# A change to a kernel

A Trainium2 kernel in Tile for eight cores. Each change is traced through the code before it is run; then its result is given, and at the end why.

## The inputs

From the reference program:

~~~python
D_MODEL = 1024
BATCH = 1
SEQ = 256
DEPTH = 1
D_MIX = 2 * D_MODEL
D_SSD = D_MIX // 2
D_SC = D_MIX - D_SSD
SSD_HEADDIM = 64
SSD_HEADS = D_SSD // SSD_HEADDIM
SSD_GROUPS = 4
SSD_HPG = SSD_HEADS // SSD_GROUPS
SSD_STATE = 128
SSD_CONV = 4
D_XBC = D_SSD + 2 * SSD_GROUPS * SSD_STATE
CHUNK = 128
SC_GROUPS = 16
SC_CONV = 3
N_META = 16
META_PAD = CHUNK - N_META
IN_COLS = D_SSD + D_XBC + SSD_HEADS + 3 * D_SC
N_EXPERT_GROUPS = 4
EXPERTS_PER_GROUP = 4
N_EXPERTS = N_EXPERT_GROUPS * EXPERTS_PER_GROUP
TOP_K = 2
D_EXPERT = 512
EPS = 1e-6
kernel_name = "hymba_ssd_shortconv_hier_moe_block"
_drawn_inputs = setup_float32
def setup_float32(seed: int = 0) -> dict:
    key = jax.random.key(0)
    ks = jax.random.split(key, 24)
    f32 = jnp.float32
    nrm = lambda k, shp, s: (jax.random.normal(k, shp, f32) * s)
    dt0 = jnp.exp(jax.random.uniform(ks[6], (DEPTH, SSD_HEADS), f32, np.log(1e-3), np.log(1e-1)))
    return {
        "x": jax.random.normal(ks[0], (BATCH, SEQ, D_MODEL), f32),
        "meta_tokens": nrm(ks[1], (N_META, D_MODEL), 1.0),
        "norm_mix": 1.0 + nrm(ks[2], (DEPTH, D_MODEL), 0.02),
        "w_in": nrm(ks[3], (DEPTH, D_MODEL, IN_COLS), D_MODEL ** -0.5),
        "ssd_conv_w": nrm(ks[4], (DEPTH, SSD_CONV, D_XBC), SSD_CONV ** -0.5),
        "ssd_conv_b": nrm(ks[5], (DEPTH, D_XBC), 0.02),
        "dt_bias": dt0 + jnp.log(-jnp.expm1(-dt0)),
        "A_log": jnp.log(jax.random.uniform(ks[7], (DEPTH, SSD_HEADS), f32, 1.0, 16.0)),
        "D_skip": 1.0 + nrm(ks[8], (DEPTH, SSD_HEADS), 0.1),
        "ssd_norm": 1.0 + nrm(ks[9], (DEPTH, D_SSD), 0.02),
        "sc_conv_w": nrm(ks[10], (DEPTH, SC_CONV, D_SC), SC_CONV ** -0.5),
        "sc_norm": 1.0 + nrm(ks[11], (DEPTH, D_SC), 0.02),
        "w_out": nrm(ks[12], (DEPTH, D_MIX, D_MODEL), D_MIX ** -0.5),
        "norm_ffn": 1.0 + nrm(ks[13], (DEPTH, D_MODEL), 0.02),
        "router_group_w": nrm(ks[14], (DEPTH, D_MODEL, N_EXPERT_GROUPS), D_MODEL ** -0.5),
        "router_group_b": nrm(ks[15], (DEPTH, N_EXPERT_GROUPS), 0.01),
        "router_expert_w": nrm(ks[16], (DEPTH, D_MODEL, N_EXPERTS), D_MODEL ** -0.5),
        "router_expert_b": nrm(ks[17], (DEPTH, N_EXPERTS), 0.01),
        "expert_w_gate": nrm(ks[18], (DEPTH, N_EXPERTS, D_MODEL, D_EXPERT), D_MODEL ** -0.5),
        "expert_w_up": nrm(ks[19], (DEPTH, N_EXPERTS, D_MODEL, D_EXPERT), D_MODEL ** -0.5),
        "expert_w_down": nrm(ks[20], (DEPTH, N_EXPERTS, D_EXPERT, D_MODEL), D_EXPERT ** -0.5),
        "norm_final": 1.0 + nrm(ks[21], (D_MODEL,), 0.02),
    }
def setup_float32(seed=0):
    import zlib
    import numpy as np
    out = dict(_drawn_inputs(seed))
    spreads = {}
    factors = {'ssd_conv_b': 2.734,
     'ssd_norm': 2.791,
     'sc_norm': 4.348,
     'norm_ffn': 3.066,
     'router_group_b': 64.0,
     'router_expert_b': 6.744,
     'norm_final': 7.586}
    for name, (base, spread) in spreads.items():
        noise = np.random.default_rng([zlib.crc32(name.encode()), seed]).standard_normal(out[name].shape)
        drawn = base * np.exp(spread * noise) if base else spread * noise
        out[name] = __import__('jax').numpy.asarray(drawn.astype(out[name].dtype))
    for name, factor in factors.items():
        out[name] = (out[name] * factor).astype(out[name].dtype)
    return out
def setup_inputs():
    return {k: jnp.asarray(v).astype(jnp.bfloat16) for k, v in setup_float32(0).items()}
~~~

## The kernel

This version passes the check below. Parts that the changes do not touch are left out, as marked.

~~~python
import numpy as np
import ml_dtypes
import concourse.bass as bass
from concourse import mybir
F32 = mybir.dt.float32
BF = mybir.dt.bfloat16
I32 = mybir.dt.int32
AF = mybir.ActivationFunctionType
OP = mybir.AluOpType
AX = mybir.AxisListType
EPS = 1e-6
DEPTH = 4
def input_shard_spec():
    e = (None, ("core_a", "core_b", "hbm"), None, None)
    return {"expert_w_gate": e, "expert_w_up": e, "expert_w_down": e}
def _consts():
    p = np.arange(128)
    ident = np.eye(128, dtype=np.float32)
    triu = (p[:, None] <= p[None, :]).astype(np.float32)
    iota1 = np.broadcast_to(np.arange(1, 65, dtype=np.float32), (128, 64))
    kmask = np.zeros((128, 3, 2), np.float32)
    kmask[:16, 0] = 0.125
# ... lines 23 to 26 left out
    lim = np.where(p[:, None] <= p[None, :], 0.0, -1e30)
# ... lines 28 to 34 left out
def kernel(tc, ins, outs):
    nc = tc.nc
    V, S, G, T, SP = nc.vector, nc.scalar, nc.gpsimd, nc.tensor, nc.sync
# ... lines 38 to 47 left out
    ):
        _n = [0]
        def ps(shape, dt=F32):
            _n[0] += 1
            return pp.tile(shape, dt, name=f"ps{_n[0]}", tag="ps")
        def st(shape, dt, name):
            return sb.tile(shape, dt, name=name)
        wk = st([128, 512], BF, "wk")
        V.memset(wk[:], 0.0)
        wkp = pw.tile([128, 512], F32, name="wkp")
        def keep_warm(n):
            for _ in range(n):
                T.matmul(wkp[:], wk[:, 0:128], wk[:], start=True, stop=True)
        keep_warm(5)
        pid = nc.partition_id([mybir.EngineType.SP, mybir.EngineType.Pool, mybir.EngineType.DVE])
        grp = pid // 2
        xin, w_in = ins["x"], ins["w_in"]
        xn = st([128, 2, 1024], BF, "xn")
        mt = st([16, 1024], BF, "mt")
        nm = st([8, 128], BF, "nm")
        cf = st([128, 262], F32, "cf")
        cb = st([128, 704], BF, "cb")
        onesf = st([128, 128], F32, "onesf")
        V.memset(onesf[:], 1.0)
        mhalf = st([128, 8], F32, "mhalf")
        V.memset(mhalf[:], -0.5)
        ssq = st([128, 3], F32, "ssq")
        V.memset(ssq[:], 1.0)
        warm = st([128, 1], F32, "warm")
        S.dma_start(out=cb[:, 0:128], in_=cb_dram[:, 0:128])
        S.dma_start(out=nm[:], in_=ins["norm_mix"][0].rearrange("(r c) -> r c", c=128))
# ... lines 79 to 81 left out
        S.dma_start(out=mt[:], in_=ins["meta_tokens"][:, :])
        S.dma_start(out=cf[:], in_=cf_dram[:, :])
        S.dma_start(out=cb[:, 128:704], in_=cb_dram[:, 128:704])
        wz = st([128, 8, 130], BF, "wz")
        wB, wC, wX, wc, wh, wb = (st([128, 8, 128], BF, "w" + c) for c in ("B", "C", "X", "c", "h", "b"))
        def wcol(off, n):
            return w_in[0, :, bass.ds(off, n)].rearrange("(k p) c -> p k c", p=128)
        SP.dma_start(out=wz[:, :, 0:128], in_=wcol(pid * 128, 128))
# ... lines 90 to 95 left out
        SP.dma_start(out=wb[:], in_=wcol(3088 + pid * 128, 128))
        def bc(ap, n):
            return ap.partition_broadcast(n)
        prow = st([26, 128], BF, "prow")
        S.dma_start(out=prow[18:26, :], in_=ins["norm_ffn"][0].rearrange("(r c) -> r c", c=128))
# ... lines 101 to 106 left out
        G.dma_start(out=dtb[:], in_=bc(ins["dt_bias"][0, bass.ds(pid * 2, 2)], 128))
        G.dma_start(out=alog[:], in_=bc(ins["A_log"][0, bass.ds(pid * 2, 2)], 128))
# ... lines 109 to 111 left out
        G.dma_start(out=prow[15:18, :], in_=ins["sc_conv_w"][0, :, bass.ds(pid * 128, 128)])
        G.dma_start(out=dsk[:], in_=bc(ins["D_skip"][0, bass.ds(pid * 2, 2)], 128))
        G.dma_start(out=gsc[:], in_=bc(ins["sc_norm"][0, bass.ds(pid * 128, 128)], 128))
        G.dma_start(out=gss[:], in_=bc(ins["ssd_norm"][0, bass.ds(pid * 128, 128)], 128))
        xo = st([32, 1024], BF, "xo")
        wr = st([128, 8, 20], BF, "wr")
        rbias = st([32, 20], BF, "rbias")
        gfin = st([32, 1024], BF, "gfin")
# ... lines 120 to 122 left out
        def load(o, i):
            ins_ = SP.dma_start(out=o, in_=i).ins
            if len(stream) >= DEPTH:
                tc.add_manual_dep(
                    ins_, stream[-DEPTH],
                    mybir.DependencyInfo(mybir.DependencyClass.Sync, mybir.DependencyReason.DATA),
                    reason="bounded queue of weight loads",
                )
            stream.append(ins_.name)
        def load_wo(lo, hi):
            for k in range(lo, hi):
                load(wo[:, k, :], wov[:, k, :])
# ... lines 135 to 153 left out
        identf, triu, iota1 = cf[:, 0:128], cf[:, 128:256], cb[:, 640:704]
        kmask = cf[:, 256:262].rearrange("p (a b) -> p a b", b=2)
        ident, striu, onesb, lim = cb[:, 0:128], cb[:, 128:256], cb[:, 256:384], cb[:, 384:512]
# ... lines 157 to 159 left out
        U = st([128, 2, 1024], BF, "U")
# ... lines 161 to 164 left out
            replica_groups=[list(range(8))],
            shared_outs=[r0[:], r1[:], U[:], cw_all[:], r3[0][:], r3[1][:], r4[:]],
            sems=7,
        ) as cc:
            sems = cc.sems
            junk = st([128, 1024], BF, "junk")
            junk2 = junk
            gmp = ps([128, 8], BF)
            T.transpose(gmp[:], nm[:], ident[0:8, 0:8])
            gm = st([128, 8], F32, "gm")
            V.tensor_copy(gm[:], gmp[:])
            V.scalar_tensor_tensor(
                out=junk2[0:16, :], in0=mt[:], scalar=1.0, in1=mt[:], op0=OP.mult, op1=OP.mult,
                accum_out=ssq[0:16, 0:1],
            )
            S.activation(junk, xn[:, 0, :], AF.Square, accum_out=ssq[:, 1:2])
            uh = st([128, 8, 272], BF, "uh")
            ul = st([128, 8, 272], BF, "ul")
            mg = st([128, 8, 16], F32, "mg")
            for k0 in (0, 2, 4, 6):
                tp = ps([128, 2, 256], BF)
                for b in range(2):
                    for k in range(2):
                        T.transpose(
                            tp[:, k, b * 128 : b * 128 + 128], xn[:, b, (k0 + k) * 128 : (k0 + k) * 128 + 128], ident,
                        )
                for k in range(2):
                    S.activation(uh[:, k0 + k, 16:272], tp[:, k, :], AF.Copy, scale=gm[:, k0 + k : k0 + k + 1])
                for k in range(2):
                    V.scalar_tensor_tensor(
                        out=ul[:, k0 + k, 16:272], in0=tp[:, k, :], scalar=gm[:, k0 + k : k0 + k + 1],
                        in1=uh[:, k0 + k, 16:272], op0=OP.mult, op1=OP.subtract,
                    )
            mp = ps([128, 8, 16], BF)
            for k in range(8):
                T.transpose(mp[:, k, :], mt[:, k * 128 : k * 128 + 128], ident[0:16, 0:16])
            V.tensor_tensor(out=mg[:], in0=mp[:], in1=gm[:, 0:8].unsqueeze(2).to_broadcast([128, 8, 16]), op=OP.mult)
            V.tensor_copy(uh[:, :, 0:16], mg[:])
            V.tensor_tensor(out=ul[:, :, 0:16], in0=mg[:], in1=uh[:, :, 0:16], op=OP.subtract)
            S.activation(junk, xn[:, 1, :], AF.Square, accum_out=ssq[:, 2:3])
            rr = st([128, 3], F32, "rr")
            rh = st([128, 3], F32, "rh")
            V.tensor_scalar(out=ssq[:], in0=ssq[:], scalar1=1.0 / 1024, scalar2=EPS, op0=OP.mult, op1=OP.add)
            G.tensor_tensor(out=rr[:], in0=ssq[:], in1=mhalf[:, 0:3], op=OP.pow)
            G.tensor_scalar(out=rh[:], in0=rr[:], scalar1=0.5, scalar2=None, op0=OP.mult)
            zP = [ps([128, 130]) for _ in range(2)]
            for k in range(8):
                for b in range(2):
                    for i, u in enumerate((uh, ul)):
                        T.matmul(
                            zP[b][:], u[:, k, 16 + b * 128 : 144 + b * 128], wz[:, k, :],
                            start=(k == 0 and i == 0), stop=(k == 7 and i == 1),
                        )
            dtm = ps([128, 2])
            for k in range(8):
                for i, u in enumerate((uh, ul)):
                    T.matmul(
                        dtm[:], u[:, k, 0:128], wz[:, k, 128:130],
                        start=(k == 0 and i == 0), stop=(k == 7 and i == 1),
                    )
            pcp = ps([128, 26], BF)
# ... lines 226 to 237 left out
            sct = [pc[:, 15 + j : 16 + j] for j in range(3)]
            def proj(w):
                p = ps([128, 272])
                for k in range(8):
                    for i, u in enumerate((uh, ul)):
                        T.matmul(p[:], w[:, k, :], u[:, k, :], start=(k == 0 and i == 0), stop=(k == 7 and i == 1))
                return p
# ... lines 245 to 252 left out
            rb2 = st([128, 272], F32, "rb2")
            def conv_scale(i, p):
                V.tensor_tensor(out=v[i][:, 3:275], in0=p[:], in1=rb[:], op=OP.mult)
            def conv_first(i):
                V.tensor_scalar(out=acc[i][:], in0=v[i][:, 3:275], scalar1=taps[i][3], scalar2=cbi[i], op0=OP.mult, op1=OP.add)
            def conv_tap(i, j):
                V.scalar_tensor_tensor(
                    out=acc[i][:], in0=v[i][:, j : j + 272], scalar=taps[i][j], in1=acc[i][:], op0=OP.mult, op1=OP.add,
                )
            def conv_tanh(i):
                S.activation(th[i][:], acc[i][:], AF.Tanh, scale=0.5)
            def silu2(i):
                V.scalar_tensor_tensor(out=xbc[i][:], in0=th[i][:], scalar=1.0, in1=acc[i][:], op0=OP.add, op1=OP.mult)
            dtv = st([128, 3, 2], F32, "dtv")
# ... lines 267 to 281 left out
            V.scalar_tensor_tensor(out=sp1[:], in0=dtv[:], scalar=-1.0, in1=dtv[:], op0=OP.mult, op1=OP.min)
            S.activation(sp1[:], sp1[:], AF.Exp)
            S.activation(rb[:], rbp[:], AF.Copy)
            for b in range(2):
                S.activation(zt[:, b, :], zP[b][:, 0:128], AF.Tanh, scale=rh[:, 1 + b : 2 + b])
            S.activation(sp2[:], sp1[:], AF.Ln, bias=1.0)
            for b in range(2):
                S.activation(zs[:, b, :], zP[b][:, 0:128], AF.Copy, scale=rh[:, 1 + b : 2 + b])
            S.activation(warm[:], onesf[:, 0:1], AF.Exp)
            G.tensor_tensor(out=rb2[:], in0=rb[:], in1=rb[:], op=OP.mult)
            G.tensor_tensor(out=sz[:], in0=zt[:], in1=zs[:], op=OP.mult)
            G.tensor_tensor(out=sz[:], in0=sz[:], in1=zs[:], op=OP.add)
            D2 = st([128, 2], F32, "D2")
            G.tensor_scalar(out=D2[:], in0=dsk[:], scalar1=0.5, scalar2=None, op0=OP.mult)
            pB = proj(wB)
            pC = proj(wC)
            conv_scale(0, pB)
            V.scalar_tensor_tensor(out=dtk[:], in0=dtv[:], scalar=0.0, in1=sp2[:], op0=OP.max, op1=OP.add)
            conv_first(0)
            V.tensor_tensor(out=dtk[:], in0=dtk[:], in1=kmask, op=OP.mult)
            conv_tap(0, 2)
            V.tensor_tensor(out=dA[:], in0=dtk[:], in1=negA[:].unsqueeze(1).to_broadcast([128, 3, 2]), op=OP.mult)
            conv_tap(0, 1)
            conv_tap(0, 0)
            conv_tanh(0)
            cs = ps([128, 12])
            dA6 = dA[:].rearrange("p a b -> p (a b)")
            T.matmul(cs[:, 0:6], triu, dA6, start=True, stop=True)
            T.matmul(cs[:, 6:12], onesf[:], dA6, start=True, stop=True)
            ar = ps([128, 2, 256])
            ard = ps([128, 2, 256])
            for dst in (ar, ard):
                for h in range(2):
                    for kt in (1, 2):
                        sl = slice((kt - 1) * 128, kt * 128)
                        T.matmul(
                            dst[:, h, sl], dA[:, kt, h : h + 1].to_broadcast([128, 128]), triu,
                            start=True, stop=(dst is ar),
                        )
                        if dst is ard:
                            T.matmul(dst[:, h, sl], ident, lim, start=False, stop=True)
            pX = proj(wX)
            ncs = st([128, 12], F32, "ncs")
            dd = st([128, 3, 2], F32, "dd")
            de = st([128, 2], F32, "de")
            conv_scale(1, pC)
            V.tensor_scalar(out=ncs[:], in0=cs[:], scalar1=-1.0, scalar2=None, op0=OP.mult)
            conv_first(1)
            V.tensor_tensor(out=dd[:].rearrange("p a b -> p (a b)"), in0=ncs[:, 0:6], in1=ncs[:, 6:12], op=OP.subtract)
            conv_tap(1, 2)
            V.tensor_tensor(out=de[:], in0=dd[:, 0, :], in1=ncs[:, 8:10], op=OP.subtract)
            conv_tap(1, 1)
            silu2(0)
            conv_tap(1, 0)
            L = st([128, 2, 640], F32, "L")
            def decay(h):
                S.activation(L[:, h, 0:128], ard[:, h, 0:128], AF.Exp, bias=ncs[:, 2 + h : 3 + h])
                S.activation(L[:, h, 128:256], ar[:, h, 128:256], AF.Exp, bias=dd[:, 1, h : h + 1])
                S.activation(L[:, h, 256:384], ard[:, h, 128:256], AF.Exp, bias=ncs[:, 4 + h : 5 + h])
                S.activation(L[:, h, 384:512], ar[:, h, 0:128], AF.Exp, bias=dd[:, 0, h : h + 1])
                S.activation(L[:, h, 512:640], ar[:, h, 128:256], AF.Exp, bias=de[:, h : h + 1])
            decay(0)
            conv_tanh(1)
            pcc = proj(wc)
            vc = st([128, 272], F32, "vc")
            conv_scale(2, pX)
            conv_first(2)
            silu2(1)
            conv_tap(2, 2)
            V.tensor_tensor(out=vc[:], in0=pcc[:], in1=rb2[:], op=OP.mult)
            conv_tap(2, 1)
            conv_tap(2, 0)
            decay(1)
            conv_tanh(2)
            cb1 = ps([128, 384])
            cb2 = ps([128, 256])
            T.matmul(cb1[:, 0:256], B2[:, 16:144], C2[:, 16:272], start=True, stop=True)
            T.matmul(cb1[:, 256:384], B2[:, 144:272], C2[:, 144:272], start=True, stop=True)
            T.matmul(cb2[:], B2[:, 0:128], C2[:, 16:272], start=True, stop=True)
            phh = proj(wh)
            M = st([128, 2, 640], F32, "M")
            V.tensor_tensor(out=M[:, :, 0:384], in0=cb1[:].unsqueeze(1).to_broadcast([128, 2, 384]), in1=L[:, :, 0:384], op=OP.mult)
            silu2(2)
            V.tensor_tensor(out=M[:, :, 384:640], in0=cb2[:].unsqueeze(1).to_broadcast([128, 2, 256]), in1=L[:, :, 384:640], op=OP.mult)
            xtp = ps([128, 3, 128])
            for kt, c0 in enumerate((0, 16, 144)):
                T.transpose(xtp[:, kt, :], X2[:, c0 : c0 + 128], identf)
            xdt = st([128, 3, 128], F32, "xdt")
            xD = st([128, 2, 128], F32, "xD")
            for h in range(2):
                hs = slice(h * 64, h * 64 + 64)
                S.activation(xD[:, :, hs], xtp[:, 1:3, hs], AF.Copy, scale=D2[:, h : h + 1])
                for kt in range(3):
                    S.activation(xdt[:, kt, hs], xtp[:, kt, hs], AF.Copy, scale=dtk[:, kt, h : h + 1])
            bP = ps([128, 2, 128])
            for b in range(2):
                for k in range(8):
                    for i, u in enumerate((uh, ul)):
                        T.matmul(
                            bP[:, b, :], u[:, k, 16 + b * 128 : 144 + b * 128], wb[:, k, :],
                            start=(k == 0 and i == 0), stop=(k == 7 and i == 1),
                        )
            V.tensor_tensor(out=vc[:], in0=vc[:], in1=phh[:], op=OP.mult)
            sv = st([128, 256], F32, "sv")
            V.tensor_scalar(out=sv[:], in0=vc[:, 16:272], scalar1=sct[2], scalar2=None, op0=OP.mult)
            for j in (1, 0):
                V.scalar_tensor_tensor(out=sv[:], in0=vc[:, 14 + j : 270 + j], scalar=sct[j], in1=sv[:], op0=OP.mult, op1=OP.add)
            bs = st([128, 2, 128], F32, "bs")
            for b in range(2):
                S.activation(bs[:, b, :], bP[:, b, :], AF.Copy, scale=rr[:, 1 + b : 2 + b])
            yp = ps([128, 2, 128])
            for qt in range(2):
                T.matmul(yp[:, qt, :], identf, xD[:, qt, :], start=(qt == 0), stop=False, skip_group_check=True)
            for h in range(2):
                for qt, blks in enumerate((((0, 1), (384, 0)), ((128, 1), (256, 2), (512, 0)))):
                    for i, (o, kt) in enumerate(blks):
                        T.matmul(
                            yp[:, qt, h * 64 : h * 64 + 64], M[:, h, o : o + 128], xdt[:, kt, h * 64 : h * 64 + 64],
                            start=False, stop=(i == len(blks) - 1), skip_group_check=True,
                        )
            svp = ps([128, 2, 128])
            for b in range(2):
                T.transpose(svp[:, b, :], sv[:, b * 128 : b * 128 + 128], identf)
            y1 = st([128, 2, 128], F32, "y1")
            s1 = st([128, 2, 129], F32, "s1")
            V.tensor_tensor(out=y1[:], in0=yp[:], in1=sz[:], op=OP.mult)
            for b in range(2):
                S.activation(junk[:, 0:128], y1[:, b, :], AF.Square, accum_out=s1[:, b, 128:129])
            V.tensor_tensor(out=s1[:, :, 0:128], in0=y1[:], in1=gss[:].unsqueeze(1).to_broadcast([128, 2, 128]), op=OP.mult)
            n1 = cc.remote_dma_broadcast_einops(r1[:], s1[:], remote_sem=sems[1], rearrange="R (S a) b f -> S (b a) R f", sizes={"a": 16})
            cc.wait_inc(sems[1], n1, acquire=[r1[:]])
# ... lines 413 to 415 left out
            s0 = st([128, 2, 128], F32, "s0")
            V.tensor_tensor(out=ysc[:], in0=svp[:], in1=bs[:], op=OP.mult)
            S.activation(ysq[:], ysc[:].rearrange("p b c -> p (b c)"), AF.Square)
            V.tensor_reduce(out=s4[:], in_=ysq[:].rearrange("p (g c) -> p g c", c=64), axis=AX.X, op=OP.add)
            V.tensor_scalar(out=s4[:], in0=s4[:], scalar1=1.0 / 64, scalar2=EPS, op0=OP.mult, op1=OP.add)
            V.tensor_tensor(out=ysc[:], in0=ysc[:], in1=gsc[:].unsqueeze(1).to_broadcast([128, 2, 128]), op=OP.mult)
            G.tensor_tensor(out=s4[:], in0=s4[:], in1=mhalf[:, 0:4], op=OP.pow)
            V.tensor_tensor(
                out=s0[:].rearrange("p b (g c) -> p (b g) c", c=64), in0=ysc[:].rearrange("p b (g c) -> p (b g) c", c=64),
                in1=s4[:].unsqueeze(2).to_broadcast([128, 4, 64]), op=OP.mult,
            )
            n0 = cc.remote_dma_broadcast_einops(r0[:], s0[:], remote_sem=sems[0], rearrange="R (S a) b f -> S (b a) R f", sizes={"a": 16})
            cc.wait_inc(sems[0], n0, acquire=[r0[:]])
            wrf = st([128, 8, 20], F32, "wrf")
            V.tensor_copy(wrf[:], wr[:])
            gf32 = gfin
            V.tensor_scalar(out=gf32[:], in0=gfin[:], scalar1=32.0, scalar2=None, op0=OP.mult)
            hp = [ps([128, 4, 64]) for _ in range(2)]
            for m in range(8):
                T.matmul(
                    hp[m // 4][:, m % 4, :], xo[:, m * 128 : m * 128 + 128], iz, start=(m % 4 == 0), stop=False,
                    skip_group_check=True,
                )
            yT = st([128, 16, 64], BF, "yT")
            def wout(k, m, last=False):
                T.matmul(
                    hp[m // 4][:, m % 4, :], wo[:, k, m * 128 : m * 128 + 128], yT[:, k, :],
                    start=False, stop=last, skip_group_check=True,
                )
            keep_warm(10)
            st4 = st([32, 4], F32, "st4")
            r1v = r1[:].rearrange("p (g e) f -> p g e f", e=2)
            V.tensor_tensor(out=st4[:], in0=r1v[:, :, 0, 128], in1=r1v[:, :, 1, 128], op=OP.add)
            V.tensor_scalar(out=st4[:], in0=st4[:], scalar1=1.0 / 256, scalar2=EPS, op0=OP.mult, op1=OP.add)
            G.tensor_tensor(out=st4[:], in0=st4[:], in1=mhalf[0:32, 0:4], op=OP.pow)
            dg = st([32, 4, 32], F32, "dg")
            V.tensor_tensor(
                out=dg[:], in0=identf[0:32, 0:32].unsqueeze(1).to_broadcast([32, 4, 32]),
                in1=st4[:].unsqueeze(2).to_broadcast([32, 4, 32]), op=OP.mult,
            )
            sdp = ps([128, 8, 32])
            for r in range(8):
                T.transpose(sdp[:, r, :], r1[:, r, 0:128], identf[0:32, 0:32])
            keep_warm(4)
            rgp = ps([128, 4, 32])
            T.matmul(rgp[:], onesf[0:32, :], dg[:].rearrange("p g t -> p (g t)"), start=True, stop=True)
            rgb = st([128, 4, 32], F32, "rgb")
            S.activation(rgb[:], rgp[:], AF.Copy)
            scp = ps([128, 8, 32])
            for r in range(8):
                T.transpose(scp[:, r, :], r0[:, r, :], identf[0:32, 0:32])
            yn = st([128, 8, 32], F32, "yn")
            V.tensor_tensor(
                out=yn[:].rearrange("p (g e) t -> p g e t", e=2), in0=sdp[:].rearrange("p (g e) t -> p g e t", e=2),
                in1=rgb[:].unsqueeze(2).to_broadcast([128, 4, 2, 32]), op=OP.mult,
            )
            S.activation(yT[:, 0:8, 0:32], yn[:], AF.Copy)
            V.tensor_tensor(out=yT[:, 0:8, 32:64], in0=yn[:], in1=yT[:, 0:8, 0:32], op=OP.subtract)
            S.activation(yT[:, 8:16, 0:32], scp[:], AF.Copy)
            V.tensor_tensor(out=yT[:, 8:16, 32:64], in0=scp[:], in1=yT[:, 8:16, 0:32], op=OP.subtract)
            for k in range(8):
                for m in range(8):
                    wout(k, m)
            for m in range(8):
                for k in range(8, 16):
                    wout(k, m, k == 15 and m % 4 == 3)
            hT = st([128, 8, 32], F32, "hT")
            hg = st([128, 8, 32], F32, "hg")
            hsq = st([128, 8, 32], F32, "hsq")
            for i in range(2):
                sl = slice(4 * i, 4 * i + 4)
                V.tensor_reduce(out=hT[:, sl], in_=hp[i][:].rearrange("p m (s t) -> p m t s", s=2), axis=AX.X, op=OP.add)
                S.activation(hsq[:, sl], hT[:, sl], AF.Square)
                V.tensor_tensor(
                    out=hg[:, sl], in0=hT[:, sl], in1=pc[:, 18 + 4 * i : 22 + 4 * i].unsqueeze(2).to_broadcast([128, 4, 32]),
                    op=OP.mult,
                )
# ... lines 493 to 529 left out
            cmb = st([32, 16], F32, "cmb")
            V.scalar_tensor_tensor(out=cmb[:], in0=em[:], scalar=t8[:, 1:2], in1=eex[:], op0=OP.is_ge, op1=OP.mult, accum_out=esum[:])
            V.tensor_tensor(out=esum[:], in0=esum[:], in1=gsum[:], op=OP.mult)
            V.reciprocal(esum[:], esum[:])
            V.tensor_scalar(out=s2w[:], in0=cmb[:], scalar1=esum[:], scalar2=None, op0=OP.mult)
            n2 = cc.remote_dma_broadcast_einops(U[:], s2[:], remote_sem=sems[2], repeat="R (b a) f -> S (R a) b f", sizes={"a": 16})
            cc.wait_inc(sems[2], n2, acquire=[U[:]])
            n5 = cc.remote_dma_broadcast_einops(cw_all[:], s2w[:], remote_sem=sems[5], repeat="R (b a) f -> S (R a) b f", sizes={"a": 16})
            cc.wait_inc(sems[5], n5, acquire=[cw_all[:]])
            hn = st([32, 1024], BF, "hn")
            for i in range(2):
                hnp = ps([32, 512])
                for m in range(4):
                    T.transpose(hnp[:, m * 128 : m * 128 + 128], hT[:, 4 * i + m, :], identf)
                S.activation(hn[:, i * 512 : i * 512 + 512], hnp[:], AF.Copy)
            keep_warm(6)
            sel = cw_all[:, :, bass.ds(pid * 2, 2)]
            msk = st([128, 2, 2], BF, "msk")
            V.tensor_scalar(out=msk[:], in0=sel, scalar1=0.0, scalar2=None, op0=OP.is_gt)
            pos = ps([128, 4])
            mskf = msk[:].rearrange("p b e -> p (b e)")
            T.matmul(pos[:], striu, mskf, start=True, stop=False, skip_group_check=True)
            T.matmul(pos[:, 2:4], onesb, msk[:, 0, :], start=False, stop=True, skip_group_check=True)
            posm = st([128, 4], F32, "posm")
            V.scalar_tensor_tensor(out=posm[:], in0=pos[:], scalar=1.0, in1=mskf, op0=OP.add, op1=OP.mult)
            P = st([128, 2, 128], BF, "P")
            Pw = st([128, 2, 128], BF, "Pw")
            for b in range(2):
                for e in range(2):
                    j = 2 * b + e
                    V.tensor_scalar(out=P[:, b, e * 64 : e * 64 + 64], in0=iota1, scalar1=posm[:, j : j + 1], scalar2=None, op0=OP.is_equal)
            Xg = st([128, 8, 128], BF, "Xg")
            for i in range(4):
                xp = ps([128, 2, 128])
                for m in range(2):
                    for b in range(2):
                        T.matmul(
                            xp[:, m, :], U[:, b, (2 * i + m) * 128 : (2 * i + m) * 128 + 128], P[:, b, :],
                            start=(b == 0), stop=(b == 1),
                        )
                if i % 2 == 0:
                    S.activation(Xg[:, 2 * i : 2 * i + 2, :], xp[:], AF.Copy)
                else:
                    V.tensor_copy(Xg[:, 2 * i : 2 * i + 2, :], xp[:])
            selw = st([128, 2, 2], F32, "selw")
            V.tensor_scalar(out=selw[:], in0=sel, scalar1=0.5, scalar2=None, op0=OP.mult)
            selwf = selw[:].rearrange("p b e -> p (b e)")
            for b in range(2):
# ... lines 578 to 583 left out
            Sc = st([128, 2, 128], BF, "Sc")
            def scatter_matrix():
                spp = ps([128, 2, 128], BF)
                for b in range(2):
                    T.transpose(spp[:, b, :], Pw[:, b, :], ident)
                V.tensor_copy(Sc[:], spp[:])
            H = st([128, 2, 4, 64], BF, "H")
# ... lines 591 to 606 left out
            Y = st([128, 1024], BF, "Y")
# ... lines 608 to 623 left out
            for c in range(2):
                for b in range(2):
                    op_ = ps([128, 512])
                    T.matmul(op_[:], Sc[:, b, :], Y[:, c * 512 : c * 512 + 512], start=True, stop=True)
                    if b == 0:
                        S.activation(s3c[c][:, b, :], op_[:], AF.Copy)
                    else:
                        V.tensor_copy(s3c[c][:, b, :], op_[:])
            for c in range(2):
                n3 = cc.remote_dma_broadcast_einops(
                    r3[c][:], s3c[c][:], remote_sem=sems[(3, 6)[c]], rearrange="R (S a) b f -> S (R a) b f", sizes={"a": 16}
                )
                cc.wait_inc(sems[(3, 6)[c]], n3, acquire=[r3[c][:]])
            keep_warm(8)
            fsq = st([32, 2], F32, "fsq")
            ft = xo
            for c in range(2):
                for b in range(2):
                    T.matmul(fp[c][:], selb[:, b * 32 : b * 32 + 32], r3[c][:, b, :], start=False, stop=(b == 1))
            def sq(c):
                S.activation(junk[0:32, 0:512], fp[c][:], AF.Square, accum_out=fsq[:, c : c + 1])
            def scaled(c):
                V.tensor_tensor(out=ft[:, c * 512 : c * 512 + 512], in0=fp[c][:], in1=gf32[:, c * 512 : c * 512 + 512], op=OP.mult)
            sq(0)
            scaled(1)
            sq(1)
            scaled(0)
            fr = st([32, 1], F32, "fr")
            V.tensor_scalar(out=fr[:], in0=fsq[:, 0:1], scalar1=fsq[:, 1:2], scalar2=1024.0 * EPS, op0=OP.add, op1=OP.add)
            G.tensor_tensor(out=fr[:], in0=fr[:], in1=mhalf[0:32, 0:1], op=OP.pow)
            s4o = s2
            V.tensor_scalar(out=s4o[:], in0=ft[:], scalar1=fr[:], scalar2=None, op0=OP.mult)
            n4 = cc.remote_dma_broadcast_einops(r4[:], s4o[:], remote_sem=sems[4], repeat="R (b a) f -> S (R a) b f", sizes={"a": 16})
            cc.wait_inc(sems[4], n4, acquire=[r4[:]])
            for b in range(2):
                (SP, S)[b].dma_start(out=out[0, b * 128 : b * 128 + 128, :], in_=r4[:, b, :])
~~~

## The check

Each version is built for the chip and then run in the instruction-level simulator with its race detector on. The run must end, and the outputs must be finite and agree with the reference within bounds. A version can fail by a data race, a semaphore race, a deadlock, NaN or inf, wrong values, a read of memory that it has not written, or a refusal by the build. The simulator fills memory that was never written with NaN and refuses most reads of bytes that still belong to an earlier tile. Tile gives a tile its slot at its first write; tiles of one tag take their slots in the order in which the code first writes them, while other ready work may be reordered; a deadlock over slots is found when the kernel is built.

## Change 1, to the kernel above

~~~diff
--- before.py
+++ after.py
@@ -58,7 +58,7 @@
         def keep_warm(n):
             for _ in range(n):
                 T.matmul(wkp[:], wk[:, 0:128], wk[:], start=True, stop=True)
-        keep_warm(5)
+        keep_warm(7)
         pid = nc.partition_id([mybir.EngineType.SP, mybir.EngineType.Pool, mybir.EngineType.DVE])
         grp = pid // 2
         xin, w_in = ins["x"], ins["w_in"]
@@ -168,16 +168,22 @@
         ) as cc:
             sems = cc.sems
             junk = st([128, 1024], BF, "junk")
-            junk2 = junk
+            Xg = st([128, 8, 128], BF, "Xg")
+            junk2 = Xg[:].rearrange("p k t -> p (k t)")
             gmp = ps([128, 8], BF)
             T.transpose(gmp[:], nm[:], ident[0:8, 0:8])
             gm = st([128, 8], F32, "gm")
             V.tensor_copy(gm[:], gmp[:])
             V.scalar_tensor_tensor(
-                out=junk2[0:16, :], in0=mt[:], scalar=1.0, in1=mt[:], op0=OP.mult, op1=OP.mult,
-                accum_out=ssq[0:16, 0:1],
+                out=junk2, in0=xn[:, 1, :], scalar=1.0, in1=xn[:, 1, :], op0=OP.mult, op1=OP.mult,
+                accum_out=ssq[:, 2:3],
             )
-            S.activation(junk, xn[:, 0, :], AF.Square, accum_out=ssq[:, 1:2])
+            S.activation(junk[:], xn[:, 0, :], AF.Square, accum_out=ssq[:, 1:2])
+            rr = st([128, 3], F32, "rr")
+            rh = st([128, 3], F32, "rh")
+            V.tensor_scalar(out=ssq[:, 1:3], in0=ssq[:, 1:3], scalar1=1.0 / 1024, scalar2=EPS, op0=OP.mult, op1=OP.add)
+            G.tensor_tensor(out=rr[:, 1:3], in0=ssq[:, 1:3], in1=mhalf[:, 0:2], op=OP.pow)
+            G.tensor_scalar(out=rh[:, 1:3], in0=rr[:, 1:3], scalar1=0.5, scalar2=None, op0=OP.mult)
             uh = st([128, 8, 272], BF, "uh")
             ul = st([128, 8, 272], BF, "ul")
             mg = st([128, 8, 16], F32, "mg")
@@ -201,12 +207,9 @@
             V.tensor_tensor(out=mg[:], in0=mp[:], in1=gm[:, 0:8].unsqueeze(2).to_broadcast([128, 8, 16]), op=OP.mult)
             V.tensor_copy(uh[:, :, 0:16], mg[:])
             V.tensor_tensor(out=ul[:, :, 0:16], in0=mg[:], in1=uh[:, :, 0:16], op=OP.subtract)
-            S.activation(junk, xn[:, 1, :], AF.Square, accum_out=ssq[:, 2:3])
-            rr = st([128, 3], F32, "rr")
-            rh = st([128, 3], F32, "rh")
-            V.tensor_scalar(out=ssq[:], in0=ssq[:], scalar1=1.0 / 1024, scalar2=EPS, op0=OP.mult, op1=OP.add)
-            G.tensor_tensor(out=rr[:], in0=ssq[:], in1=mhalf[:, 0:3], op=OP.pow)
-            G.tensor_scalar(out=rh[:], in0=rr[:], scalar1=0.5, scalar2=None, op0=OP.mult)
+            S.activation(junk[0:16, :], mt[:], AF.Square, accum_out=ssq[0:16, 0:1])
+            V.tensor_scalar(out=ssq[:, 0:1], in0=ssq[:, 0:1], scalar1=1.0 / 1024, scalar2=EPS, op0=OP.mult, op1=OP.add)
+            G.tensor_tensor(out=rr[:, 0:1], in0=ssq[:, 0:1], in1=mhalf[:, 0:1], op=OP.pow)
             zP = [ps([128, 130]) for _ in range(2)]
             for k in range(8):
                 for b in range(2):
@@ -293,6 +296,7 @@
             G.tensor_tensor(out=sz[:], in0=sz[:], in1=zs[:], op=OP.add)
             D2 = st([128, 2], F32, "D2")
             G.tensor_scalar(out=D2[:], in0=dsk[:], scalar1=0.5, scalar2=None, op0=OP.mult)
+            wrf = st([128, 8, 20], F32, "wrf")
             pB = proj(wB)
             pC = proj(wC)
             conv_scale(0, pB)
@@ -304,91 +308,81 @@
             conv_tap(0, 1)
             conv_tap(0, 0)
             conv_tanh(0)
+            pX = proj(wX)
             cs = ps([128, 12])
             dA6 = dA[:].rearrange("p a b -> p (a b)")
             T.matmul(cs[:, 0:6], triu, dA6, start=True, stop=True)
             T.matmul(cs[:, 6:12], onesf[:], dA6, start=True, stop=True)
             ar = ps([128, 2, 256])
-            ard = ps([128, 2, 256])
-            for dst in (ar, ard):
-                for h in range(2):
-                    for kt in (1, 2):
-                        sl = slice((kt - 1) * 128, kt * 128)
-                        T.matmul(
-                            dst[:, h, sl], dA[:, kt, h : h + 1].to_broadcast([128, 128]), triu,
-                            start=True, stop=(dst is ar),
-                        )
-                        if dst is ard:
-                            T.matmul(dst[:, h, sl], ident, lim, start=False, stop=True)
-            pX = proj(wX)
+            for h in range(2):
+                for kt in (1, 2):
+                    T.matmul(
+                        ar[:, h, (kt - 1) * 128 : kt * 128], dA[:, kt, h : h + 1].to_broadcast([128, 128]), triu,
+                        start=True, stop=True,
+                    )
             ncs = st([128, 12], F32, "ncs")
             dd = st([128, 3, 2], F32, "dd")
             de = st([128, 2], F32, "de")
+            L = st([128, 2, 640], F32, "L")
             conv_scale(1, pC)
+            conv_first(1)
+            silu2(0)
+            conv_tap(1, 2)
+            conv_tap(1, 1)
+            conv_tap(1, 0)
+            conv_tanh(1)
+            conv_scale(2, pX)
             V.tensor_scalar(out=ncs[:], in0=cs[:], scalar1=-1.0, scalar2=None, op0=OP.mult)
-            conv_first(1)
+            conv_first(2)
             V.tensor_tensor(out=dd[:].rearrange("p a b -> p (a b)"), in0=ncs[:, 0:6], in1=ncs[:, 6:12], op=OP.subtract)
-            conv_tap(1, 2)
+            conv_tap(2, 2)
             V.tensor_tensor(out=de[:], in0=dd[:, 0, :], in1=ncs[:, 8:10], op=OP.subtract)
-            conv_tap(1, 1)
-            silu2(0)
-            conv_tap(1, 0)
-            L = st([128, 2, 640], F32, "L")
-            def decay(h):
-                S.activation(L[:, h, 0:128], ard[:, h, 0:128], AF.Exp, bias=ncs[:, 2 + h : 3 + h])
+            silu2(1)
+            conv_tap(2, 1)
+            conv_tap(2, 0)
+            for h in range(2):
                 S.activation(L[:, h, 128:256], ar[:, h, 128:256], AF.Exp, bias=dd[:, 1, h : h + 1])
-                S.activation(L[:, h, 256:384], ard[:, h, 128:256], AF.Exp, bias=ncs[:, 4 + h : 5 + h])
                 S.activation(L[:, h, 384:512], ar[:, h, 0:128], AF.Exp, bias=dd[:, 0, h : h + 1])
                 S.activation(L[:, h, 512:640], ar[:, h, 128:256], AF.Exp, bias=de[:, h : h + 1])
-            decay(0)
-            conv_tanh(1)
+            conv_tanh(2)
             pcc = proj(wc)
+            for h in range(2):
+                for kt in range(2):
+                    T.matmul(
+                        ar[:, h, kt * 128 : kt * 128 + 128], ident, lim, start=False, stop=True, skip_group_check=True
+                    )
             vc = st([128, 272], F32, "vc")
-            conv_scale(2, pX)
-            conv_first(2)
-            silu2(1)
-            conv_tap(2, 2)
-            V.tensor_tensor(out=vc[:], in0=pcc[:], in1=rb2[:], op=OP.mult)
-            conv_tap(2, 1)
-            conv_tap(2, 0)
-            decay(1)
-            conv_tanh(2)
+            for h in range(2):
+                S.activation(L[:, h, 0:128], ar[:, h, 0:128], AF.Exp, bias=ncs[:, 2 + h : 3 + h])
+                S.activation(L[:, h, 256:384], ar[:, h, 128:256], AF.Exp, bias=ncs[:, 4 + h : 5 + h])
             cb1 = ps([128, 384])
             cb2 = ps([128, 256])
             T.matmul(cb1[:, 0:256], B2[:, 16:144], C2[:, 16:272], start=True, stop=True)
             T.matmul(cb1[:, 256:384], B2[:, 144:272], C2[:, 144:272], start=True, stop=True)
             T.matmul(cb2[:], B2[:, 0:128], C2[:, 16:272], start=True, stop=True)
             phh = proj(wh)
+            silu2(2)
+            V.tensor_tensor(out=vc[:], in0=pcc[:], in1=rb2[:], op=OP.mult)
             M = st([128, 2, 640], F32, "M")
             V.tensor_tensor(out=M[:, :, 0:384], in0=cb1[:].unsqueeze(1).to_broadcast([128, 2, 384]), in1=L[:, :, 0:384], op=OP.mult)
-            silu2(2)
             V.tensor_tensor(out=M[:, :, 384:640], in0=cb2[:].unsqueeze(1).to_broadcast([128, 2, 256]), in1=L[:, :, 384:640], op=OP.mult)
             xtp = ps([128, 3, 128])
             for kt, c0 in enumerate((0, 16, 144)):
                 T.transpose(xtp[:, kt, :], X2[:, c0 : c0 + 128], identf)
             xdt = st([128, 3, 128], F32, "xdt")
             xD = st([128, 2, 128], F32, "xD")
+            V.tensor_tensor(
+                out=xdt[:].rearrange("p a (h c) -> p a h c", c=64), in0=xtp[:].rearrange("p a (h c) -> p a h c", c=64),
+                in1=dtk[:].unsqueeze(3).to_broadcast([128, 3, 2, 64]), op=OP.mult,
+            )
             for h in range(2):
                 hs = slice(h * 64, h * 64 + 64)
                 S.activation(xD[:, :, hs], xtp[:, 1:3, hs], AF.Copy, scale=D2[:, h : h + 1])
-                for kt in range(3):
-                    S.activation(xdt[:, kt, hs], xtp[:, kt, hs], AF.Copy, scale=dtk[:, kt, h : h + 1])
-            bP = ps([128, 2, 128])
-            for b in range(2):
-                for k in range(8):
-                    for i, u in enumerate((uh, ul)):
-                        T.matmul(
-                            bP[:, b, :], u[:, k, 16 + b * 128 : 144 + b * 128], wb[:, k, :],
-                            start=(k == 0 and i == 0), stop=(k == 7 and i == 1),
-                        )
             V.tensor_tensor(out=vc[:], in0=vc[:], in1=phh[:], op=OP.mult)
             sv = st([128, 256], F32, "sv")
             V.tensor_scalar(out=sv[:], in0=vc[:, 16:272], scalar1=sct[2], scalar2=None, op0=OP.mult)
             for j in (1, 0):
                 V.scalar_tensor_tensor(out=sv[:], in0=vc[:, 14 + j : 270 + j], scalar=sct[j], in1=sv[:], op0=OP.mult, op1=OP.add)
-            bs = st([128, 2, 128], F32, "bs")
-            for b in range(2):
-                S.activation(bs[:, b, :], bP[:, b, :], AF.Copy, scale=rr[:, 1 + b : 2 + b])
             yp = ps([128, 2, 128])
             for qt in range(2):
                 T.matmul(yp[:, qt, :], identf, xD[:, qt, :], start=(qt == 0), stop=False, skip_group_check=True)
@@ -399,6 +393,17 @@
                             yp[:, qt, h * 64 : h * 64 + 64], M[:, h, o : o + 128], xdt[:, kt, h * 64 : h * 64 + 64],
                             start=False, stop=(i == len(blks) - 1), skip_group_check=True,
                         )
+            bP = ps([128, 2, 128])
+            for b in range(2):
+                for k in range(8):
+                    for i, u in enumerate((uh, ul)):
+                        T.matmul(
+                            bP[:, b, :], u[:, k, 16 + b * 128 : 144 + b * 128], wb[:, k, :],
+                            start=(k == 0 and i == 0), stop=(k == 7 and i == 1),
+                        )
+            bs = st([128, 2, 128], F32, "bs")
+            for b in range(2):
+                S.activation(bs[:, b, :], bP[:, b, :], AF.Copy, scale=rr[:, 1 + b : 2 + b])
             svp = ps([128, 2, 128])
             for b in range(2):
                 T.transpose(svp[:, b, :], sv[:, b * 128 : b * 128 + 128], identf)
@@ -426,10 +431,7 @@
             )
             n0 = cc.remote_dma_broadcast_einops(r0[:], s0[:], remote_sem=sems[0], rearrange="R (S a) b f -> S (b a) R f", sizes={"a": 16})
             cc.wait_inc(sems[0], n0, acquire=[r0[:]])
-            wrf = st([128, 8, 20], F32, "wrf")
-            V.tensor_copy(wrf[:], wr[:])
             gf32 = gfin
-            V.tensor_scalar(out=gf32[:], in0=gfin[:], scalar1=32.0, scalar2=None, op0=OP.mult)
             hp = [ps([128, 4, 64]) for _ in range(2)]
             for m in range(8):
                 T.matmul(
@@ -442,12 +444,16 @@
                     hp[m // 4][:, m % 4, :], wo[:, k, m * 128 : m * 128 + 128], yT[:, k, :],
                     start=False, stop=last, skip_group_check=True,
                 )
-            keep_warm(10)
+            S.activation(warm[:], onesf[:, 0:1], AF.Sqrt)
+            G.tensor_copy(wrf[:], wr[:])
+            G.tensor_scalar(out=gf32[:], in0=gfin[:], scalar1=32.0, scalar2=None, op0=OP.mult)
+            keep_warm(12)
             st4 = st([32, 4], F32, "st4")
             r1v = r1[:].rearrange("p (g e) f -> p g e f", e=2)
             V.tensor_tensor(out=st4[:], in0=r1v[:, :, 0, 128], in1=r1v[:, :, 1, 128], op=OP.add)
             V.tensor_scalar(out=st4[:], in0=st4[:], scalar1=1.0 / 256, scalar2=EPS, op0=OP.mult, op1=OP.add)
-            G.tensor_tensor(out=st4[:], in0=st4[:], in1=mhalf[0:32, 0:4], op=OP.pow)
+            S.activation(st4[:], st4[:], AF.Sqrt)
+            V.reciprocal(st4[:], st4[:])
             dg = st([32, 4, 32], F32, "dg")
             V.tensor_tensor(
                 out=dg[:], in0=identf[0:32, 0:32].unsqueeze(1).to_broadcast([32, 4, 32]),
@@ -456,7 +462,7 @@
             sdp = ps([128, 8, 32])
             for r in range(8):
                 T.transpose(sdp[:, r, :], r1[:, r, 0:128], identf[0:32, 0:32])
-            keep_warm(4)
+            keep_warm(3)
             rgp = ps([128, 4, 32])
             T.matmul(rgp[:], onesf[0:32, :], dg[:].rearrange("p g t -> p (g t)"), start=True, stop=True)
             rgb = st([128, 4, 32], F32, "rgb")
@@ -472,7 +478,9 @@
             S.activation(yT[:, 0:8, 0:32], yn[:], AF.Copy)
             V.tensor_tensor(out=yT[:, 0:8, 32:64], in0=yn[:], in1=yT[:, 0:8, 0:32], op=OP.subtract)
             S.activation(yT[:, 8:16, 0:32], scp[:], AF.Copy)
+            S.activation(warm[:], onesf[:, 0:1], AF.Exp)
             V.tensor_tensor(out=yT[:, 8:16, 32:64], in0=scp[:], in1=yT[:, 8:16, 0:32], op=OP.subtract)
+            keep_warm(4)
             for k in range(8):
                 for m in range(8):
                     wout(k, m)
@@ -542,7 +550,7 @@
                 for m in range(4):
                     T.transpose(hnp[:, m * 128 : m * 128 + 128], hT[:, 4 * i + m, :], identf)
                 S.activation(hn[:, i * 512 : i * 512 + 512], hnp[:], AF.Copy)
-            keep_warm(6)
+            keep_warm(11)
             sel = cw_all[:, :, bass.ds(pid * 2, 2)]
             msk = st([128, 2, 2], BF, "msk")
             V.tensor_scalar(out=msk[:], in0=sel, scalar1=0.0, scalar2=None, op0=OP.is_gt)
@@ -558,7 +566,6 @@
                 for e in range(2):
                     j = 2 * b + e
                     V.tensor_scalar(out=P[:, b, e * 64 : e * 64 + 64], in0=iota1, scalar1=posm[:, j : j + 1], scalar2=None, op0=OP.is_equal)
-            Xg = st([128, 8, 128], BF, "Xg")
             for i in range(4):
                 xp = ps([128, 2, 128])
                 for m in range(2):
@@ -634,7 +641,8 @@
                     r3[c][:], s3c[c][:], remote_sem=sems[(3, 6)[c]], rearrange="R (S a) b f -> S (R a) b f", sizes={"a": 16}
                 )
                 cc.wait_inc(sems[(3, 6)[c]], n3, acquire=[r3[c][:]])
-            keep_warm(8)
+            S.activation(warm[:], onesf[:, 0:1], AF.Sqrt)
+            keep_warm(9)
             fsq = st([32, 2], F32, "fsq")
             ft = xo
             for c in range(2):
@@ -650,7 +658,8 @@
             scaled(0)
             fr = st([32, 1], F32, "fr")
             V.tensor_scalar(out=fr[:], in0=fsq[:, 0:1], scalar1=fsq[:, 1:2], scalar2=1024.0 * EPS, op0=OP.add, op1=OP.add)
-            G.tensor_tensor(out=fr[:], in0=fr[:], in1=mhalf[0:32, 0:1], op=OP.pow)
+            S.activation(fr[:], fr[:], AF.Sqrt)
+            V.reciprocal(fr[:], fr[:])
             s4o = s2
             V.tensor_scalar(out=s4o[:], in0=ft[:], scalar1=fr[:], scalar2=None, op0=OP.mult)
             n4 = cc.remote_dma_broadcast_einops(r4[:], s4o[:], remote_sem=sems[4], repeat="R (b a) f -> S (R a) b f", sizes={"a": 16})
~~~

### Trace

1. The diff in order.
 - `keep_warm(7)`: bank `wkp` only.
 - `Xg` is declared early. `junk2` becomes its flat view, and VectorE squares `xn[:, 1, :]` into it, with `ssq[:, 2:3]` as accumulator.
 - `rr`, `rh` are split: columns 1:3 early, column 0 of `rr` late, column 0 of `rh` nowhere printed. The meta square moves to ScalarE.
 - `wrf` is declared early. Its cast and the `gf32` scaling move to GpSimd.
 - `pX = proj(wX)` moves ahead of `cs`.
 - `ard` goes away. `ar` takes four `start=True` matmuls, is read by three Exps per head, then takes four `ident, lim` matmuls with `start=False`, then two more Exps per head.
 - Convolution order changes, `xdt` becomes one VectorE operation, and `bP`/`bs` move after `yp`.
 - Two `pow` operations become Sqrt plus reciprocal, with Sqrt and Exp warm-ups and other `keep_warm` counts.

2. Statistics at the top. `V.memset(ssq[:], 1.0)` fills [128, 3]. The two early accumulators write columns 1 and 2 on 128 partitions, and the late one writes column 0 on partitions 0 to 15; partitions 16 to 127 keep 1.0. The scaling of 1:3 and of 0:1 covers each column once. `rr` receives 1:3 and 0:1, so all three columns are written. `mhalf[:, 0:2]` and `mhalf[:, 0:1]` match the widths and hold -0.5.

3. Is column 0 of `rh` read? The printed readers are `rh[:, 1 + b : 2 + b]` for b = 0 and 1, columns 1 and 2. Lines 226 to 237, 245 to 252 and 267 to 281 are left out, so no reader of column 0 is shown.

4. `Xg` as scratch. [128, 8, 128] BF flattens to 1024 elements, matching `xn[:, 1, :]`. The same tile is written again by the four gather trips, 2 x 128 columns each, 8 rows in all, before the experts can use it. Tile tracks the two writes on one tile, so this is a write-after-write dependency and no stale scratch survives.

5. GpSimd moves. `G.tensor_copy(wrf[:], wr[:])` and the `gfin` scaling touch SBUF only, which GpSimd needs since it has no PSUM port. `wrf` has its writer before any printed reader, and `gf32` is read only by `scaled` at the end. The in-place multiply uses identical input and output patterns.

6. PSUM slots. Allocation order is now pB, pC, pX, cs, ar, pcc, cb1, cb2, phh, xtp, yp, bP, svp. The pool size is left out. pB, pC and pX free at `conv_scale(0..2)`, cs at `ncs`, pcc at `vc`. The lim matmuls on TensorE follow `pcc` and need the first six Exps, which need `ncs`, `dd`, `de` and so `cs`, already issued. No Exp of that first batch depends on a later TensorE instruction, so no loop appears there. With one bank fewer live (`ard` gone) pressure falls.

7. `xdt` as one operation. Output [128, 3, 2, 64], in0 from PSUM `xtp`, in1 `dtk` [128, 3, 2, 1] broadcast from SBUF: a single PSUM input, legal on VectorE. Element (kt, h, c) is `xtp` times `dtk[:, kt, h]`, as the six removed activations gave. This closes.

8. Now `ar`. Its shape [128, 2, 256] in F32 is 2 x 256 x 4 = 2048 bytes per partition, exactly one bank, all four quadrants. The loop runs
 - (h=0, kt=1): columns 0:128, `start=True`;
 - (h=0, kt=2): columns 128:256, `start=True`;
 - (h=1, kt=1): columns 256:384, `start=True`;
 - (h=1, kt=2): columns 384:512, `start=True`.
 Which written-bits stand afterwards? The Trainium skill's PSUM page says that a first matmul of a group clears the bits, but not the data, over the whole 2 KiB bank in the quadrants written, then sets its own columns. So the second clears the first's bits, and so on. At the end only columns 384:512 have bits set. Data in all four blocks is intact, so the first batch of Exps reads correct values.

9. Does the printed code itself depend on that bank-wide clear? `hp` uses `start=(m % 4 == 0)` for four blocks of one bank, and `yp` uses `start=(qt == 0)`. Blocks without a start are correct there because the one start cleared the bits of the whole bank. So both rest on the same rule.

10. The lim pass: `T.matmul(ar[:, h, kt * 128 : ...], ident, lim, start=False, stop=True, skip_group_check=True)`. Block 0:128: bit clear, overwritten by `lim`. Block 128:256: overwritten. Block 256:384: overwritten. Block 384:512: bit set, added. Nothing restarts the bank between, because `pcc` is another tile and two live tiles never share a bank. In the old code each `ard` start was followed at once by its own lim matmul, before the next clear; that pairing is what the change removed. `skip_group_check` silences the group check and does not alter the bits.

11. What do the second Exps then compute? The intended value is exp(cs_q - cs_k) for k <= q and 0 elsewhere, at most 1. With the block overwritten, `L[:, 0, 0:128]`, `L[:, 0, 256:384]` and `L[:, 1, 0:128]` become exp(0 - cs_k) for k <= q. `ncs` is -cs, a running sum of dt times |A| over up to 128 tokens, positive and growing. The cross terms -1e30 still give 0.

12. Finite or not? `A_log` gives A from 1 to 16, and `dt0` runs from 1e-3 to 1e-1 on a log scale. The projected term has about unit spread, so mean dt is near 1.6 times dt0. A head with dt0 = 0.01 and A = 8 reaches 128 x 0.016 x 8, about 16, finite but near 1e7. A head with dt0 = 0.06 and A = 12 reaches about 147, past 88.7, where fp32 exp becomes inf. The condition is roughly dt0 x A > 0.42, about one head in seven by these distributions, with 16 heads over eight cores and three of four blocks bad. At least one overflow is very likely. The 0.125 in `kmask` is presumably undone inside `negA`; `_consts` and the `negA` line are partly left out, so that scaling is not confirmed.

13. Spread. `M[:, :, 0:384]` multiplies `cb1` by inf, giving inf, and `yp` sums it with mixed signs, giving inf or NaN. `y1`, its square and the norm follow, and every core receives `s1` by broadcast. Without overflow the values are still far wrong.

14. Remaining places. `st4` and `fr` are positive before Sqrt, since EPS is added to sums of squares, so the reciprocal is finite on good data. `bs` uses `rr[:, 1 + b]`, written early. The warm-ups write only `warm`.

15. Weighing. The lost accumulation in three blocks of `ar` is certain on every schedule, since TensorE's writes land in issue order. Its form is most likely overflow to inf in the decay Exp; finite but wrong values are the alternative if no affected head decays far enough. The open question on `rh` column 0 ranks far below. The forecast is a failure by inf or NaN.

Verdict before the run: it produces NaN or inf (chance of passing: 4 in 100).

### Result

The version produced NaN or inf.

~~~text
concourse.bass_interp.WorkerFailure: Worker process crashed during simulation: 1 (exit code 1), 3 (exit code 1), 5 (exit code 1), 6 (exit code 1), 7 (exit code 1), 8 (exit code 1)
Worker 1 raised bass_rust.NonfiniteError: dt.float32@ps16_474_set:[[512, 128], [1, 128]]_acted has 55 nonfinite elements, 0.335693359375%
(The other workers' errors are in this exception's `raised`, and on stderr.)
~~~

## Trying a fix

Steps 8, 10 and 11 found it. Worker 1's `ps16_474_set` is likely `ar`: row pitch 512 matches its 2 x 256 columns, and 55 of 128 x 128 Exp results are nonfinite, 0.3357%. A single start must clear the bank, so that every `lim` matmul adds.

~~~diff
--- before.py
+++ after.py
@@ -319,5 +319,5 @@
                     T.matmul(
                         ar[:, h, (kt - 1) * 128 : kt * 128], dA[:, kt, h : h + 1].to_broadcast([128, 128]), triu,
-                        start=True, stop=True,
+                        start=(h == 0 and kt == 1), stop=True, skip_group_check=True,
                     )
             ncs = st([128, 12], F32, "ncs")
~~~

The first matmul clears the bank's bits. The other three find theirs clear, overwrite and set them, so all four `lim` matmuls add and the masked Exps stay at most 1. `yp` and `hp` already rely on one start per bank in queue order. No tile or slot is added. What remains is a later fault that the early stop hid, such as wrong values or an unwritten column behind the left-out lines; the build already passed. Chance of passing: 88 in 100.

The patched version passed the check.

The run confirms the single start: with one clear per bank, the `lim` matmuls add and the outputs agree with the reference. The patch cures the fault and gives up nothing of the change, since `ard` stays gone and no order is added. No run tried it without `skip_group_check=True`, so the need for that flag is not proven. That `ps16` is `ar` rests on left-out lines. The patched version was not run on a chip.

## Why change 1 failed

The deciding rule is the Trainium skill's PSUM page: a start matmul clears the written-bits, not the data, of the whole bank in the quadrants it writes.

In the earlier kernel each `ard` start was followed at once by its own `lim` matmul.

A chip would be harmed too: the page gives this bank-wide clear as measured on trn2, with wrong numbers and no error raised (not run).

The trace in hindsight. The forecast was right. Step 8 decided it, with steps 10 and 11 carrying it to the Exp.

The recounts agree: 2 x 256 x 4 = 2048 bytes, 128 x 0.016 x 8 is about 16, 128 x 0.096 x 12 is about 147, and 88.7 / (128 x 1.65) is about 0.42, where 1.65 is the factor that step 12 rounds to 1.6.

Step 12 was an estimate and rested partly on the left-out `negA` and `_consts` lines. The result settles its open doubt: an Exp does overflow. Step 13's spread through `M` and `s1` was not run on worker 1, which stopped at the activation. Step 3's doubt about column 0 of `rh` lay in left-out lines; the patched version keeps that code and passes.

To carry over. When matmuls that add to a block are moved away from that block's start matmul, list every start in the same 2 KiB bank and quadrants in between. On trn2 each one clears the bits of the blocks already written, so a later `start=False` overwrites them.
